# A change to a kernel

A Trainium2 kernel in raw Bass. Each change is traced through the code before it is run; then its result is given, and at the end why.

## The inputs

From the reference program:

~~~python
D_MODEL = 1024
BATCH = 1
SEQ = 1024
DEPTH = 1
CHUNK = 64
Q_BLOCK = 128
HEAD_DIM = 64
NORM_EPS = 1e-6
DA_HEADS = 4
DA_QK_WIDTH = DA_HEADS * 2 * HEAD_DIM
DA_V_WIDTH = DA_HEADS * 2 * HEAD_DIM
SW_HEADS = 8
SW_KV_HEADS = 2
SW_WINDOW = 128
SW_PREV_CHUNKS = SW_WINDOW // CHUNK - 1
SW_Q_WIDTH = SW_HEADS * HEAD_DIM
SW_KV_WIDTH = SW_KV_HEADS * HEAD_DIM
SSM_INNER = D_MODEL
SSM_HEAD_DIM = 64
SSM_HEADS = SSM_INNER // SSM_HEAD_DIM
SSM_GROUPS = 2
SSM_STATE = 128
SSM_CONV = 4
SSM_CONV_DIM = SSM_INNER + 2 * SSM_GROUPS * SSM_STATE
MLP_HIDDEN = 4 * D_MODEL
N_BRANCHES = 3
IN_SPLITS = (DA_QK_WIDTH, DA_QK_WIDTH, DA_V_WIDTH,
             SW_Q_WIDTH, SW_KV_WIDTH, SW_KV_WIDTH,
             SSM_INNER, SSM_CONV_DIM, SSM_HEADS,
             N_BRANCHES * D_MODEL)
D_IN_PROJ = sum(IN_SPLITS)
BRANCH_WIDTHS = (DA_V_WIDTH, SW_Q_WIDTH, SSM_INNER)
BRANCH_IN = sum(BRANCH_WIDTHS)
N_ALIBI_HEADS = SW_HEADS + DA_HEADS
SW_SLOPES = ALIBI_SLOPES[:SW_HEADS]
~~~

The reference program's inputs, by name, type and shape:

~~~text
x: float32 [1, 1024, 1024]
c: float32 [1, 1024]
ada_w: float32 [1, 1024, 6144]
ada_b: float32 [1, 6144]
norm_mix_g: float32 [1, 1024]
w_in: float32 [1, 1024, 7952]
da_lambda_q1: float32 [1, 64]
da_lambda_k1: float32 [1, 64]
da_lambda_q2: float32 [1, 64]
da_lambda_k2: float32 [1, 64]
da_subln_g: float32 [1, 128]
sw_sinks: float32 [1, 8]
ssm_conv_w: float32 [1, 4, 1536]
ssm_conv_b: float32 [1, 1536]
ssm_dt_bias: float32 [1, 16]
ssm_A_log: float32 [1, 16]
ssm_D: float32 [1, 16]
ssm_norm_g: float32 [1, 1024]
w_branch: float32 [1, 2048, 1024]
w_out: float32 [1, 1024, 1024]
norm_mlp_g: float32 [1, 1024]
w_mlp1: float32 [1, 1024, 4096]
w_mlp2: float32 [1, 4096, 1024]
final_norm_g: float32 [1024]
~~~

## The kernel

This version passes the check below. Parts that the changes do not touch are left out, as marked.

~~~python
from contextlib import ExitStack, contextmanager
import numpy as np
import concourse.bass as bass
from concourse import mybir
F32 = mybir.dt.float32
F32R = mybir.dt.float32r
ALU = mybir.AluOpType
ACT = mybir.ActivationFunctionType
P = 128
T = 1024
D = 1024
KT = D // P
NT = T // P
HALF = 512
# ... lines 15 to 17 left out
GROUPS = 2
GH = 8
HD = 64
HEADS = GROUPS * GH
# ... lines 22 to 28 left out
N_AB = N_DT + 1
N_SSM = N_AB + 3 * KT
N_C = N_SSM + 10 * GROUPS
# ... lines 32 to 44 left out
K_ID, K_TRI, K_ALL = 0, P, 2 * P
# ... lines 46 to 50 left out
    def mark(self, ins):
        ins.then_inc(self.sem, 1)
        self.k += 1
# ... lines 54 to 64 left out
def build(nc, x_in, c_in, ada_in, w_in, par_in, con_in, da_tab, sw_tab, lam_v, out):
    with ExitStack() as ctx:
        def sb(name, shape, dt=F32):
            return ctx.enter_context(nc.sbuf_tensor(name, shape, dt))
        def sem(name):
            return ctx.enter_context(nc.semaphore(name))
        h_hi = sb("h_hi", [P, KT, T], F32R)
        h_lo = sb("h_lo", [P, KT, T], F32R)
        u_hi = sb("u_hi", [P, KT, T], F32R)
        u_lo = sb("u_lo", [P, KT, T], F32R)
# ... lines 75 to 103 left out
        dtm = tile[:, 12, :].rearrange("p (n x) -> p n x", n=8)
        id_ = con[:, K_ID:K_ID + P]
        tri = con[:, K_TRI:K_TRI + P]
        acc = [ctx.enter_context(nc.psum_tensor(f"acc{i}", [P, T], F32)) for i in range(2)]
        wk = [ctx.enter_context(nc.psum_tensor(f"wk{i}", [P, T], F32)) for i in range(2)]
        bank = [wk[0][:, 0:HALF], wk[0][:, HALF:T], wk[1][:, 0:HALF], wk[1][:, HALF:T]]
# ... lines 110 to 112 left out
        S = {}
# ... lines 114 to 134 left out
        acc_free = [S["acc_free0"], S["acc_free1"]]
# ... lines 136 to 139 left out
        def _(sp):
            sp.dma_start(par[:], par_in).then_inc(S["par_in"], 16)
            sp.dma_start(tile[:, 11, 0:4 * HD], lam_v).then_inc(S["lam_in"], 16)
# ... lines 143 to 162 left out
        def _(pool):
            def split(b, n, trip, first):
                pool.wait_ge(w_in_s[b], trip * 16 + 16)
                if not first:
                    pool.wait_ge(S["block_done"], n - 1)
# ... lines 168 to 170 left out
                pool.tensor_tensor(flat(w_lo[b][:]), raw[:, b], flat(w_hi[b][:].bitcast(F32)),
                                   ALU.subtract).then_inc(S["split_ready"], 1)
# ... lines 173 to 179 left out
        def _(pe):
            def step(b, pair, k, rhs_hi, rhs_lo, psum=None):
                if k == 0:
                    pe.wait_ge(S["split_ready"], pair * 2 + b + 1)
                    pe.wait_ge(acc_free[b], pair + 1)
                mm = terms(b, k, rhs_hi, rhs_lo, k, acc[b], k == 0, k == KT - 1)
                if k == KT - 1:
                    mm.then_inc(S["block_done"], 1)
            def terms(b, k, rhs_hi, rhs_lo, kr, psum, first, last):
                for t, (w, r) in enumerate(((w_hi, rhs_hi), (w_hi, rhs_lo), (w_lo, rhs_hi))):
                    for half in range(2):
                        cols = slice(half * HALF, (half + 1) * HALF)
                        mm = pe.matmul(psum[:, cols], w[b][:, k, :], r[:, kr, cols],
                                       start=first and t == 0, stop=last and t == 2)
                return mm
            def dense(b, pair, rhs_hi, rhs_lo, moving=None):
                pe.wait_ge(S["split_ready"], pair * 2 + b + 1)
                pe.wait_ge(acc_free[b], pair + 1)
                for k in range(KT):
                    if moving is not None:
                        pe.wait_ge(moving[0], moving[1] + k + 1)
                    mm = terms(b, k, rhs_hi, rhs_lo, k, acc[b], k == 0, k == KT - 1)
                mm.then_inc(S["block_done"], 1)
            def row_means(total, signal, at=0, psum=None):
                for c in range(NT):
                    mm = pe.matmul((psum or bank[3])[:, at + c:at + c + 1], total[:, c * P:(c + 1) * P], ones[:, 0:1],
                                   start=True, stop=True)
                mm.then_inc(signal, 1)
            def broadcast(signal, psum=None):
                for c in range(NT):
                    mm = pe.matmul((psum or wk[0])[:, c * P:(c + 1) * P], rstd[:, c:c + 1].to_broadcast([P, P]), id_,
                                   start=True, stop=True)
                mm.then_inc(signal, 1)
            def modulation(b, slot, trip):
                pe.wait_ge(ada_s[slot], trip * 16 + 16)
                for k in range(KT):
                    mm = pe.matmul(bank[2][:, b:b + 1], tile[:, 8 + slot, k * P:(k + 1) * P], c_sb[:, k:k + 1],
                                   start=k == 0, stop=k == KT - 1)
                mm.then_inc(S["mod_done"], 1)
# ... lines 219 to 226 left out
            def turn_v(b, triple):
                pe.wait_ge(S["qkv_ready"], triple * 3 + 1)
                for j in range(NT):
                    mm = pe.transpose(acc[b][:, j * P:(j + 1) * P], tile[:, 10, j * P:(j + 1) * P], id_)
                mm.then_inc(S["v_turned"], 1)
# ... lines 232 to 235 left out
            def da_head(t, s):
                head = t * 2 + s
                kt, qt, vt = (0, 11)[s], (1, 2)[s], (3, 12)[s]
                done = [0]
                def steps(count):
                    for _ in range(count):
                        n = 3 * (s + 1) + done[0] // KT
                        step(n % 2, t * 3 + n // 2, done[0] % KT, h_hi, h_lo)
                        done[0] += 1
                def scores(i, m):
# ... lines 246 to 248 left out
                    for lo in range(0, (i + 1) * P, HALF):
                        hi = min(lo + HALF, (i + 1) * P)
                        mm = pe.matmul(wk[0][:, lo:hi], tile[rows, qt, i * P:(i + 1) * P], tile[rows, kt, lo:hi],
                                       start=True, stop=True)
                    mm.then_inc(S["scored"], 1)
                def turn(i, half):
# ... lines 255 to 259 left out
                    for j in range(4 * half, min(4 * half + 4, i + 1)):
                        mm = pe.transpose(bank[2][:, (j % 4) * P:(j % 4 + 1) * P], tile[:, src, j * P:(j + 1) * P], id_)
                    mm.then_inc(S["turned"], 1)
                def attend(i, half):
# ... lines 264 to 267 left out
                    for j in range(4 * half, min(4 * half + 4, i + 1)):
                        at = (n % 2) * HALF + (j % 4) * P
                        mm = pe.matmul(bank[3][:, (i % 4) * P:(i % 4 + 1) * P], tile[:, vt, j * P:(j + 1) * P],
                                       tile[:, 9, at:at + P], start=j == 0, stop=j == i)
                    mm.then_inc(S["pv_done"], 1)
# ... lines 273 to 304 left out
            def sw_pair(t, s):
                j = t * 2 + s
                qt = (1, 2)[s]
                done = [0]
                def steps(count):
                    for _ in range(count):
                        n = N_SW + 3 + s
                        step(n % 2, t + n // 2, done[0], h_hi, h_lo)
                        done[0] += 1
                def scores(i):
# ... lines 315 to 317 left out
                    for g in range(2):
                        rows = slice(g * HD, (g + 1) * HD)
                        mm = pe.matmul(bank[g][:, 256 - w:256], tile[rows, qt, i * P:(i + 1) * P],
                                       tile[rows, 0, lo:lo + w], start=True, stop=True)
                    mm.then_inc(S["sw_scored"], 1)
                def turn(i):
                    pe.wait_ge(S["sw_weighted"], j * NT + i + 1)
                    pe.wait_ge(S["sw_turned_sb"], j * NT + i + 1)
                    for g in range(2):
                        for kb in range(0 if i else 1, 2):
                            at = (g * 2 + kb) * P
                            src = (i % 2) * HALF + g * 256 + kb * P
                            mm = pe.transpose(bank[2][:, at:at + P], tile[:, 5 + (i % 4) // 2, src:src + P], id_)
                    mm.then_inc(S["sw_turned"], 1)
                def attend(i):
# ... lines 333 to 335 left out
                    for g in range(2):
                        rows = slice(g * HD, (g + 1) * HD)
                        for kb in range(0 if i else 1, 2):
                            jj = i - 1 + kb
                            at = (i % 2) * HALF + (g * 2 + kb) * P
                            mm = pe.matmul(bank[3][rows, (i % 4) * P:(i % 4 + 1) * P],
                                           tile[:, 3, jj * P + g * HD:jj * P + (g + 1) * HD],
                                           tile[:, 9, at:at + P], start=kb == (0 if i else 1), stop=kb == 1)
                    mm.then_inc(S["sw_out"], 1)
                steps(2)
                pe.wait_ge(S["sw_qkv"], j + 1)
                for i in range(NT):
# ... lines 348 to 353 left out
                    if i == 4:
                        pe.wait_ge(S["da_sq"], j * 2 + 2)
                        row_means(tile[:, 8, :], S["da_ms"], 0, acc[s])
                        row_means(tile[:, 12, :], S["da_ms"], NT, acc[s])
# ... lines 358 to 360 left out
                broadcast(S["da_bcast"], acc[s])
# ... lines 362 to 366 left out
            with pe.Fori(0, SW_PAIRS // 2) as t:
# ... lines 368 to 371 left out
            for c in range(NT):
                mm = pe.transpose(bank[0][:, c * HEADS:(c + 1) * HEADS], tile[0:HEADS, 1, c * P:(c + 1) * P], id_[0:HEADS, 0:HEADS])
            mm.then_inc(S["dt_turned"], 1)
            pe.wait_ge(S["sw_turned_sb"], SW_PAIRS * NT + 1)
            with pe.Fori(0, KT // 2) as t:
                for s in range(2):
                    for q in range(3):
                        n = N_AB + 3 * s + q
                        pair = t * 3 + n // 2
                        if q < 2:
                            dense(n % 2, pair, h_hi, h_lo)
                        else:
                            pe.wait_ge(S["split_ready"], pair * 2 + n % 2 + 1)
                            pe.wait_ge(S["ab_free"], t * 2 + s + 1)
                            for k in range(KT):
                                mm = terms(n % 2, k, u_hi, u_lo, k, wk[0] if k < 4 else acc[n % 2],
                                           k % 4 == 0, k % 4 == 3)
                                if k == 3:
                                    pe.wait_ge(acc_free[n % 2], pair + 1)
                            mm.then_inc(S["block_done"], 1)
                    for q in range(4):
                        pe.wait_ge(ada_s[q % 2], t * 64 + (8 + 2 * s + q // 2) * 16 + 16)
                        for k in range(KT):
                            mm = pe.matmul(bank[2][:, bass.ds(t * 8 + (16 + 4 * s + q), 1)],
                                           tile[:, 8 + q % 2, k * P:(k + 1) * P], c_sb[:, k:k + 1],
                                           start=k == 0, stop=k == KT - 1)
                        mm.then_inc(S["mod_done"], 1)
            pe.wait_ge(S["dt_da"], 1)
            pe.wait_ge(S["ab_free"], KT + 1)
            a_tok = dtm[:, 0, :]
            pe.matmul(bank[1][:, 0:P], a_tok, tri, start=True, stop=True)
# ... lines 403 to 415 stand in the diff
                        pe.wait_ge(S["btok_ready"], g * NT + c)
                        pe.wait_ge(S["g_masked"], g * NT + c)
                    for j in range(4):
                        mm = pe.transpose(bank[0][:, j * P:(j + 1) * P], tile[:, j, cols], id_)
                    mm.then_inc(S["x_turned"], 1)
# ... lines 421 to 454 stand in the diff
                    dense(n % 2, t + n // 2, u_hi, u_lo, (S["merged_ready"], 0) if s == 0 else None)
            pe.wait_ge(S["x1_sum"], KT)
            row_means(tile[:, 11, :], S["n2_ms"])
            pe.wait_ge(S["n2_rstd"], 1)
            broadcast(S["n2_bcast"])
            with pe.Fori(0, QUARTERS) as q4:
                with pe.Fori(0, KT // 2) as t:
                    for s in range(2):
                        n = N_MLP + s
                        dense(n % 2, q4 * 8 + t + n // 2, h_hi, h_lo, (S["n2_ready"], 0) if s == 0 else None)
                with pe.Fori(0, KT // 2) as t:
                    for s in range(2):
                        n = N_MLP + 8 + s
                        dense(n % 2, q4 * 8 + t + n // 2, u_hi, u_lo, (S["hid_ready"], q4 * 8) if s == 0 else None)
            pe.wait_ge(S["f_sum"], KT)
            row_means(tile[:, 11, :], S["f_ms"])
            pe.wait_ge(S["f_rstd"], 1)
            broadcast(S["f_bcast"])
        @block.scalar
        def _(act):
            act.sem_inc(S["o_saved"], 16)
            act.sem_inc(S["merged_saved"], 16)
            def root(width, signal):
                act.activation(rms[:, 1, 0:NT], rms[:, 0, 0:NT], ACT.Sqrt, bias=eps[:, 0:1], scale=1.0 / width
                               ).then_inc(signal, 1)
            for k in range(KT):
                act.wait_ge(x_in_s[k // 2], 16)
                if k >= 2:
                    act.wait_ge(S["sq_used"], k - 1)
                act.activation(tile[:, 10 + 2 * (k % 2), :], xres[k], ACT.Square).then_inc(S["sq_ready"], 1)
            act.wait_ge(S["lam_dots"], 2)
            act.activation(lam[:, 2:4], lam[:, 0:2], ACT.Exp).then_inc(S["lam_exps"], 1)
            act.wait_ge(S["root_ready"], 1)
            root(D, S["root_ready"])
            for k in range(KT):
                act.wait_ge(S["h_scaled"], k + 1)
                act.activation(h_hi[:, k, :], xres[k], ACT.Identity, bias=mod[:, k:k + 1]).then_inc(S["h_hi_ready"], 1)
            def triple_v(b, triple):
                act.wait_ge(S["block_done"], triple * 3 + 1)
                act.activation(tile[:, 10, :], acc[b][:], ACT.Copy).then_inc(S["qkv_ready"], 1)
            def triple_v_tok(b, dst, triple):
                act.wait_ge(S["v_turned"], triple + 1)
                act.activation(tile[:, dst, :], acc[b][:], ACT.Copy).then_inc(S["v_tok"], 1)
                act.wait_ge(S["v_tok"], triple + 1)
                act.sem_inc(acc_free[b], 1)
            def triple_kq(b, q, dst, triple):
                act.wait_ge(S["block_done"], triple * 3 + q + 1)
                act.activation(tile[:, dst, :], acc[b][:], ACT.Copy).then_inc(S["qkv_ready"], 1)
                act.wait_ge(S["qkv_ready"], triple * 3 + q + 1)
                act.sem_inc(acc_free[b], 1)
# ... lines 505 to 509 left out
            def da_head(s, head):
# ... lines 511 to 552 left out
                act.dma_start(o_d[bass.ds(head, 1)].rearrange("a p t -> (a p) t"), tile[:, 10, :]).then_inc(S["o_saved"], 16)
# ... lines 554 to 556 left out
            act.sem_inc(S["sw_qkv"], 1)
            act.sem_inc(S["sw_turned_sb"], 1)
            act.wait_ge(S["o_saved"], 16 * DA_HEADS + 16)
            with act.Fori(0, SW_PAIRS // 2) as t:
                for s in range(2):
# ... lines 562 to 567 left out
                    def exps(i):
# ... lines 569 to 574 left out
                        cols = slice(2 * (i % 4), 2 * (i % 4) + 2)
                        act.activation(swe[:, cols], swd[:, cols], ACT.Exp).then_inc(S["sw_exped"], 1)
# ... lines 577 to 584 left out
                    def out_hi(half):
                        act.wait_ge(S["sw_out"], j * NT + 4 * half + 4)
                        act.activation(u_hi[:, bass.ds(j + 4, 1), half * HALF:(half + 1) * HALF].rearrange("p a t -> p (a t)"),
                                       bank[3], ACT.Copy).then_inc(S["sw_hi"], 1)
                    for i in range(NT):
# ... lines 590 to 592 left out
                        if i == 2:
                            act.wait_ge(S["da_clipped"], j * 2 + 2)
                            act.activation(tile[:, 8, :], tile[:, 8, :], ACT.Square).then_inc(S["da_sq"], 1)
                            act.activation(tile[:, 12, :], tile[:, 10, :], ACT.Square, scale=2.0 ** -30).then_inc(S["da_sq"], 1)
# ... lines 597 to 601 left out
                    act.wait_ge(S["block_done"], j + N_SW + 4)
                    act.activation(tile[:, (2, 1)[s], :], acc[n % 2][:], ACT.Copy).then_inc(S["sw_qkv"], 1)
                    act.wait_ge(S["sw_qkv"], j + 2)
                    act.sem_inc(acc_free[n % 2], 1)
# ... lines 606 to 609 left out
                    act.activation(u_hi[:, bass.ds(j, 1), :].rearrange("p a t -> p (a t)"), tile[:, 12, :], ACT.Copy
                                   ).then_inc(S["da_hi"], 1)
            act.wait_ge(S["dt_abs"], 1)
            act.activation(dtm[:, 2, :], dtm[:, 1, :], ACT.Exp, scale=-1.0)
            act.activation(exp_a[:], par[:, C_ALOG:C_ALOG + HEADS], ACT.Exp).then_inc(S["dt_exp"], 1)
            with act.Fori(0, KT // 2) as t:
                for s in range(2):
                    m = t * 2 + s
                    for q in range(4):
                        b = 4 * s + q
                        act.wait_ge(S["mod_done"], t * 8 + (16 + b - 1))
                        act.dma_start(tile[:, 8 + q % 2, :], ada_in[bass.ds(t * 8 + (16 + b), 1)].rearrange("a p c -> (a p) c")
                                      ).then_inc(ada_s[q % 2], 16)
                        if q < 2:
                            n = N_AB + 3 * s + q
                            act.wait_ge(S["block_done"], m * 3 + (N_AB + q + 1))
                            if q == 0:
                                act.wait_ge(S["gates_free"], m + 1)
                            act.activation(tile[:, q, :], acc[n % 2][:], ACT.Sigmoid).then_inc(S["gate_ready"], 1)
                            act.wait_ge(S["gate_ready"], m * 2 + q + 1)
                            act.sem_inc(acc_free[n % 2], 1)
                    act.wait_ge(S["merged_out"], m + 1)
                    act.dma_start(merged_d[bass.ds(m, 1)].rearrange("a p t -> (a p) t"), tile[:, 4 + s, :]
                                  ).then_inc(S["merged_saved"], 16)
            act.wait_ge(S["cs_ready"], 1)
            act.activation(dtm[:, 5, :], bank[1][:, 2 * P:3 * P], ACT.Exp)
            act.activation(dtm[:, 1, :], bank[1][:, 0:P], ACT.Copy).then_inc(S["cs_copied"], 1)
            act.wait_ge(S["cs_copied"], 1)
            act.dma_start(cs_d, dtm[:, 1, :]).then_inc(S["cs_saved"], 16)
            act.wait_ge(S["dt_diff"], 1)
            act.activation(dtm[:, 6, :], dtm[:, 6, :], ACT.Exp).then_inc(S["dt_decays"], 1)
            act.wait_ge(S["cs_saved"], 16)
            with act.Fori(0, GROUPS) as g:
                def load_sums(c):
                    act.dma_start(tile[:, 6 + c % 2, :],
                                  cs_d[bass.ds(g * GH + c * HEADS, GH), :].rearrange("r l -> (r l)").partition_broadcast(P)
                                  ).then_inc(S["csb_in"], 16)
                for q in range(6):
                    dst = tile[:, (4, 5, 0, 1, 2, 3)[q], :]
                    act.wait_ge(S["block_done"], g * 10 + (N_SSM + q + 1))
                    if q == 0:
                        act.wait_ge(S["z_used"], g * 10 + 1)
                    act.activation(dst, acc[(q + 1) % 2][:], ACT.Identity, bias=gpar[:, 5 * q + 4:5 * q + 5],
# ... lines 653 to 687 stand in the diff
                    act.wait_ge(S["ssm_scaled"], g * 4 + j + 1)
                    act.activation(u_hi[:, bass.ds(g * 4 + j, 1), :].rearrange("p a t -> p (a t)"), tile[:, j, :], ACT.Copy
                                   ).then_inc(S["ssm_hi"], 1)
            act.wait_ge(S["merged_saved"], 16 * KT + 16)
            act.wait_ge(S["z_used"], 21)
            with act.Fori(0, KT // 2) as t:
                for s in range(2):
                    m = t * 2 + s
                    act.wait_ge(S["c_free"], m + 1)
                    act.dma_start(tile[:, 10 + s, :], merged_d[bass.ds(m, 1)].rearrange("a p t -> (a p) t")
                                  ).then_inc(merged_s[s], 16)
                    act.wait_ge(S["block_done"], m * 2 + (N_C + 1))
                    act.activation(tile[:, 8 + s, :], acc[1][:], ACT.Sigmoid).then_inc(S["c_gate"], 1)
                    act.wait_ge(S["c_gate"], m + 1)
                    act.sem_inc(acc_free[1], 1)
            for k in range(KT):
                act.wait_ge(S["merged_all"], KT)
                act.activation(u_hi[:, k, :], tile[:, k, :], ACT.Copy).then_inc(S["merged_hi"], 1)
            for k in range(KT):
                act.wait_ge(S["merged_ready"], k + 1)
                act.dma_start(tile[:, k, :], x_in[k]).then_inc(S["x2_in"], 16)
            for k in range(KT):
                act.wait_ge(S["x1_ready"], k + 1)
                if k >= 2:
                    act.wait_ge(S["x1_sum"], k - 1)
                act.activation(tile[:, 10 + 2 * (k % 2), :], xres[k], ACT.Square).then_inc(S["x1_sq"], 1)
            act.wait_ge(S["n2_root"], 1)
            root(D, S["n2_root"])
            for k in range(KT):
                act.wait_ge(S["n2_scaled"], k + 1)
                act.activation(h_hi[:, k, :], tile[:, 8 + k % 2, :], ACT.Identity, bias=mod[:, 24 + k:25 + k]
                               ).then_inc(S["n2_hi"], 1)
            with act.Fori(0, QUARTERS) as q4:
                with act.Fori(0, KT // 2) as t:
                    for s in range(2):
                        b = (N_MLP + s) % 2
                        m = q4 * 8 + t * 2 + s
                        act.wait_ge(S["block_done"], q4 * 16 + t * 2 + (N_MLP + s + 1))
                        act.wait_ge(S["relu_free"], m + 1)
                        act.activation(tile[:, 8 + s, :], acc[b][:], ACT.Relu).then_inc(S["hid_relu"], 1)
                        act.wait_ge(S["hid_relu"], m + 1)
                        act.sem_inc(acc_free[b], 1)
                        act.wait_ge(S["hid_sq"], m + 1)
                        act.activation(u_hi[:, bass.ds(t * 2 + s, 1), :].rearrange("p a t -> p (a t)"), tile[:, 10 + s, :], ACT.Copy
                                       ).then_inc(S["hid_hi"], 1)
            for k in range(KT):
# ... lines 734 to 736 left out
                act.activation(tile[:, 10 + 2 * (k % 2), :], xres[k], ACT.Square).then_inc(S["f_sq"], 1)
# ... lines 738 to 744 left out
        def _(dve):
            own = Steps(dve, S["dve_own"])
            dve.sem_inc(S["gates_free"], 1)
            dve.sem_inc(S["c_free"], 2)
            dve.sem_inc(S["relu_free"], 2)
            def squares_sum(first_wait, used, base=0):
                for k in range(KT):
# ... lines 752 to 755 left out
                    else:
                        dve.wait_ge(used, base + k)
                        dve.tensor_tensor(tile[:, 11, :], tile[:, 11, :], src, ALU.add).then_inc(used, 1)
            def factor(ms, root, inverse, n):
                dve.wait_ge(ms, n + 1)
                dve.tensor_copy(rms[:, 0, :], bank[3][:, 0:NT]).then_inc(root, 1)
                dve.wait_ge(root, n * 2 + 2)
                dve.reciprocal(rstd[:], rms[:, 1, :]).then_inc(inverse, 1)
            dve.memset(ones[:], 1.0).then_inc(acc_free[0], 1)
            dve.memset(eps[:], EPS).then_inc(acc_free[1], 1)
# ... lines 766 to 799 left out
            def da_head(head):
                def bias(i, m):
# ... lines 802 to 807 left out
                    dve.tensor_tensor_reduce(tile[:, (5, 6, 7, 8)[col], 0:w], wk[0][:, 0:w], tile[:, 4, T - w:T], SCALE, NEG,
                                             ALU.add, ALU.max, mxp[:, col:col + 1]).then_inc(S["biased"], 1)
                    dve.wait_ge(S["biased"], head * 16 + 2 * i + m + 1)
                    dve.tensor_scalar(mx[:, col:col + 1], mxp[:, col:col + 1], -1.0, None, ALU.mult).then_inc(S["negmax"], 1)
                def weigh(i):
# ... lines 813 to 820 left out
                    dve.scalar_tensor_tensor(out=p0, in0=p0, scalar=rc[:, col:col + 1], in1=p1,
                                             op0=ALU.mult, op1=ALU.add).then_inc(S["weighted"], 1)
# ... lines 823 to 835 left out
            dve.sem_inc(S["sw_biased"], 1)
            dve.sem_inc(S["sw_split"], 1)
            dve.sem_inc(S["da_hi"], 1)
            def sw_pair(s, j):
                def soften(i):
# ... lines 841 to 853 left out
                    cols = slice(2 * (i % 4), 2 * (i % 4) + 2)
# ... lines 855 to 860 left out
                def weigh(i):
                    cols = slice(2 * (i % 4), 2 * (i % 4) + 2)
# ... lines 863 to 899 left out
                dst = bass.ds(j, 1)
# ... lines 901 to 910 left out
            def factor_da(j):
                dve.wait_ge(S["da_ms"], j * 2 + 2)
                s1, s2 = rms[:, 0, :], rms[:, 1, :]
                big, low, fac = rms[:, 2, :], rms[:, 3, :], rms[:, 4, :]
# ... lines 915 to 927 left out
                dve.tensor_tensor(rms[:, 0, :], low, s2, ALU.add).then_inc(S["da_root"], 1)
# ... lines 929 to 963 left out
            dve.scalar_tensor_tensor(out=heads(dtm[:, 0, :]), in0=heads(dt_), scalar=-1.0,
                                     in1=exp_a[:].unsqueeze(1).to_broadcast([P, NT, HEADS]),
                                     op0=ALU.mult, op1=ALU.mult).then_inc(S["dt_da"], 1)
            dve.sem_inc(S["ab_free"], 1)
            with dve.Fori(0, KT // 2) as t, own.loop(t, 4, KT // 2):
                for s in range(2):
# ... lines 970 to 972 left out
                    dve.wait_ge(S["block_done"], m * 3 + (N_AB + 3))
                    own.mark(dve.tensor_tensor(tile[:, 2, :], tile[:, 0, :], wk[0][:], ALU.mult))
                    own.mark(dve.tensor_tensor(tile[:, 3, :], tile[:, 1, :], acc[b][:], ALU.mult))
                    own.settle()
                    dve.sem_inc(acc_free[b], 1)
                    dve.sem_inc(S["ab_free"], 1)
                    dve.sem_inc(S["gates_free"], 1)
                    dve.wait_ge(S["merged_saved"], t * 32 + 16)
                    dve.tensor_tensor(tile[:, 4 + s, :], tile[:, 2, :], tile[:, 3, :], ALU.add).then_inc(S["merged_out"], 1)
                    dve.wait_ge(S["merged_out"], m + 1)
            dve.wait_ge(S["mod_done"], 48)
            dve.tensor_tensor(mod[:, 16:48], bank[2][:, 16:48], par[:, C_ADAB + 16:C_ADAB + 48], ALU.add
                              ).then_inc(S["mod_rest"], 1)
            dve.wait_ge(S["mod_rest"], 1)
            own.mark(dve.scalar_tensor_tensor(out=a_mlp[:], in0=mod[:, 32:40], scalar=1.0,
                                              in1=par[:, C_GMLP:C_GMLP + 8], op0=ALU.add, op1=ALU.mult))
            dve.wait_ge(S["cs_copied"], 1)
            own.mark(dve.tensor_copy(dtm[:, 7, :], bank[1][:, P:2 * P]))
            own.settle()
            dve.tensor_tensor(dtm[:, 6, :], bank[1][:, 2 * P:3 * P], dtm[:, 7, :], ALU.subtract).then_inc(S["dt_diff"], 1)
            dve.wait_ge(S["dt_decays"], 1)
            own.mark(dve.tensor_tensor(dtm[:, 6, :], dtm[:, 6, :], dt_, ALU.mult))
            own.settle()
            dve.sem_inc(S["cs_copied"], 1)
            with dve.Fori(0, GROUPS) as g, own.loop(g, 14 + NT + 4, GROUPS):
                own.mark(dve.tensor_copy(gpar[:, 0:30], par[:, bass.ds(g * 30 + C_CONV, 30)]))
                own.mark(dve.tensor_copy(gpar[:, 30:34], par[:, bass.ds(g * 4 + C_D, 4)]))
                own.settle()
                dve.sem_inc(S["z_used"], 1)
                for q in range(6):
                    dst = tile[:, (4, 5, 0, 1, 2, 3)[q], :]
                    src = acc[(q + 1) % 2]
                    dve.wait_ge(S["conv_first"], g * 6 + q + 1)
                    for tap in (2, 1, 0):
                        lag = 3 - tap
                        ins = dve.scalar_tensor_tensor(out=dst[:, lag:T], in0=src[:, 0:T - lag],
                                                       scalar=gpar[:, 5 * q + tap:5 * q + tap + 1], in1=dst[:, lag:T],
                                                       op0=ALU.mult, op1=ALU.add)
                        if tap:
                            own.mark(ins)
                            own.settle()
                        else:
                            ins.then_inc(S["conv_done"], 1)
# ... lines 1016 to 1048 stand in the diff
                                                 in1=bank[3][:, j * P:(j + 1) * P], op0=ALU.mult, op1=ALU.add
                                                 ).then_inc(S["y_taken"], 1)
                    own.mark(dve.tensor_tensor(byhead(tile[:, 11, 0:HALF]), byhead(tile[:, 11, 0:HALF]),
                                               dtm[:, 5, now].unsqueeze(2).to_broadcast([P, GH, HD]), ALU.mult))
                    own.settle()
# ... lines 1054 to 1070 stand in the diff
                for j in range(5):
                    if j < 4:
                        dve.scalar_tensor_tensor(out=tile[:, j, :], in0=tile[:, j, :],
                                                 scalar=par[:, bass.ds(g * 4 + (C_GSSM + j), 1)], in1=wk[0][:],
                                                 op0=ALU.mult, op1=ALU.mult).then_inc(S["ssm_scaled"], 1)
                    if j:
                        dve.wait_ge(S["ssm_hi"], g * 4 + j)
                        dst = bass.ds(g * 4 + j - 1, 1)
                        dve.tensor_tensor(u_lo[:, dst, :].rearrange("p a t -> p (a t)"), tile[:, j - 1, :],
                                          u_hi[:, dst, :].rearrange("p a t -> p (a t)").bitcast(F32), ALU.subtract
                                          ).then_inc(S["y_split"], 1)
                dve.wait_ge(S["y_split"], g * 4 + 4)
                for _n in range(5):
                    dve.sem_inc(S["z_used"], 1)
            dve.sem_inc(S["z_used"], 1)
            with dve.Fori(0, KT // 2) as t, own.loop(t, 2, KT // 2):
                for s in range(2):
                    m = t * 2 + s
                    dve.wait_ge(S["c_gate"], m + 1)
                    dve.wait_ge(S["block_done"], m * 2 + (N_C + 2))
                    own.mark(dve.tensor_tensor(tile[:, 8 + s, :], tile[:, 8 + s, :], acc[0][:], ALU.mult))
                    own.settle()
                    dve.sem_inc(acc_free[0], 1)
                    dve.wait_ge(merged_s[s], t * 16 + 16)
                    dst = tile[:, bass.ds(m, 1), :].rearrange("p a t -> p (a t)")
                    dve.tensor_tensor(dst, tile[:, 8 + s, :], tile[:, 10 + s, :], ALU.add).then_inc(S["merged_all"], 1)
                    dve.wait_ge(S["merged_all"], m + 1)
                    dve.sem_inc(S["c_free"], 1)
            for k in range(KT):
                dve.wait_ge(S["merged_hi"], k + 1)
                dve.tensor_tensor(u_lo[:, k, :], tile[:, k, :], u_hi[:, k, :].bitcast(F32), ALU.subtract
                                  ).then_inc(S["merged_ready"], 1)
            for k in range(KT):
                b = (N_OUT + k) % 2
                dve.wait_ge(S["block_done"], N_OUT + k + 1)
                dve.wait_ge(S["x2_in"], 16 * KT)
                dve.scalar_tensor_tensor(out=xres[k], in0=acc[b][:], scalar=mod[:, 16 + k:17 + k], in1=xres[k],
                                         op0=ALU.mult, op1=ALU.add).then_inc(S["x1_ready"], 1)
                dve.wait_ge(S["x1_ready"], k + 1)
                dve.sem_inc(acc_free[b], 1)
# ... lines 1111 to 1114 left out
                else:
                    dve.wait_ge(S["x1_sum"], k)
                    dve.tensor_tensor(tile[:, 11, :], tile[:, 11, :], src, ALU.add).then_inc(S["x1_sum"], 1)
# ... lines 1118 to 1131 left out
            with dve.Fori(0, QUARTERS) as q4:
                with dve.Fori(0, KT // 2) as t:
                    for s in range(2):
# ... lines 1135 to 1139 left out
                        dve.sem_inc(S["relu_free"], 1)
                        dst = bass.ds(t * 2 + s, 1)
# ... lines 1142 to 1145 left out
                with dve.Fori(0, KT // 2) as t:
                    for s in range(2):
                        b = (N_MLP + 8 + s) % 2
                        m = q4 * 8 + t * 2 + s
                        dve.wait_ge(S["block_done"], q4 * 16 + t * 2 + (N_MLP + 8 + s + 1))
                        xk = tile[:, bass.ds(t * 2 + s, 1), :].rearrange("p a t -> p (a t)")
                        dve.scalar_tensor_tensor(out=xk, in0=acc[b][:], scalar=mod[:, bass.ds(t * 2 + (40 + s), 1)], in1=xk,
                                                 op0=ALU.mult, op1=ALU.add).then_inc(S["x2_ready"], 1)
                        dve.wait_ge(S["x2_ready"], m + 1)
                        dve.sem_inc(acc_free[b], 1)
# ... lines 1156 to 1184 left out
def kernel(**inputs):
# ... lines 1186 to 1188 left out
    cols = lambda v: v.reshape(-1, P).T
# ... lines 1190 to 1199 left out
    pair = lambda v, ax: np.concatenate([np.take(v, range(64 * h, 64 * h + 64), ax) for j in range(4) for h in (j, j + 4)], ax)
# ... lines 1201 to 1254 left out
~~~

## The check

Each version is built for the chip and then run in the instruction-level simulator with its race detector on. The run must end, and the outputs must be finite and agree with the reference within bounds. A version can fail by a data race, a semaphore race, a deadlock, NaN or inf, wrong values, a read of memory that it has not written, or a refusal by the build. The simulator fills memory that was never written with NaN and refuses most reads of bytes that still belong to an earlier tile.

## Change 1, to the kernel above

~~~diff
--- before.py
+++ after.py
@@ -403,13 +403,16 @@
             pe.matmul(bank[1][:, P:2 * P], tri, a_tok, start=True, stop=True)
             pe.matmul(bank[1][:, 2 * P:3 * P], ones[:].to_broadcast([P, P]), a_tok, start=True, stop=True
                       ).then_inc(S["cs_ready"], 1)
-            with pe.Fori(0, GROUPS) as g:
-                for q in range(6):
-                    dense((q + 1) % 2, g * 5 + (N_SSM + q) // 2, h_hi, h_lo)
-                pe.wait_ge(S["conv_silu"], g * 6 + 6)
-                pe.wait_ge(S["cs_copied"], 2)
-                pe.wait_ge(S["mod_rest"], 1)
-                for c in range(NT):
+            def dense_and_norm(b, pair, g):
+                for k in range(KT):
+                    step(b, pair, k, h_hi, h_lo)
+                    if k == 3:
+                        pe.wait_ge(S["ssm_sq"], g * 4 + 4)
+                        row_means(tile[:, 10, :], S["ssm_ms"])
+                pe.wait_ge(S["ssm_rstd"], g + 1)
+                broadcast(S["ssm_bcast"])
+            for g in range(GROUPS):
+                def turn_chunk(c):
                     cols = slice(c * P, (c + 1) * P)
                     if c:
                         pe.wait_ge(S["xd_ready"], g * 16 + 2 * c)
@@ -421,34 +424,69 @@
                     pe.transpose(bank[1][:, 0:P], tile[:, 4, cols], id_)
                     pe.matmul(bank[1][:, P:2 * P], tile[:, 4, cols], tile[:, 5, cols], start=True, stop=True
                               ).then_inc(S["g_ready"], 1)
+                def chunk_state(c):
                     pe.wait_ge(S["xd_ready"], g * 16 + 2 * c + 2)
                     pe.wait_ge(S["btok_ready"], g * NT + c + 1)
+                    pe.wait_ge(S["state_ready"], g * (NT + 1) + c + 1)
+                    pe.matmul(bank[2][:, :], tile[:, 11, HALF:HALF + P], tile[:, 12, 0:HALF], start=True, stop=True
+                              ).then_inc(S["s_ready"], 1)
+                def chunk_out(c):
+                    pe.wait_ge(S["m_ready"], g * 16 + 2 * c + 2)
+                    pe.wait_ge(S["state_ready"], g * (NT + 1) + c + 1)
                     if c:
-                        pe.wait_ge(S["state_ready"], g * (NT + 1) + c + 1)
                         pe.wait_ge(S["y_taken"], g * NT * 4 + 4 * c)
-                    else:
-                        pe.wait_ge(S["state_ready"], g * (NT + 1) + 1)
-                    pe.matmul(bank[2][:, :], tile[:, 11, HALF:HALF + P], tile[:, 10, HALF:T], start=True, stop=True
-                              ).then_inc(S["s_ready"], 1)
-                    pe.wait_ge(S["m_ready"], g * 16 + 2 * c + 2)
                     for r in range(GH):
                         rows = slice((r % 2) * HD, (r % 2 + 1) * HD)
                         o = bank[3][rows, (r // 2) * P:(r // 2 + 1) * P]
-                        pe.matmul(o, tile[:, 10, r * HD:(r + 1) * HD], tile[:, 8, r * P:(r + 1) * P],
+                        xd = (c % 2) * HALF + r * HD
+                        pe.matmul(o, tile[:, 10, xd:xd + HD], tile[:, 6 + c % 2, r * P:(r + 1) * P],
                                   start=True, stop=False)
-                        mm = pe.matmul(o, tile[:, 11, r * HD:(r + 1) * HD], tile[:, 9, r * P:(r + 1) * P],
+                        mm = pe.matmul(o, tile[:, 11, r * HD:(r + 1) * HD], tile[:, 8 + c % 2, r * P:(r + 1) * P],
                                        start=False, stop=True)
                     mm.then_inc(S["y_ready"], 1)
-                for q in range(6, 10):
-                    dense((q + 1) % 2, g * 5 + (N_SSM + q) // 2, h_hi, h_lo)
-                pe.wait_ge(S["ssm_sq"], g * 4 + 4)
-                row_means(tile[:, 7, :], S["ssm_ms"])
-                pe.wait_ge(S["ssm_rstd"], g + 1)
-                broadcast(S["ssm_bcast"])
-            with pe.Fori(0, KT // 2) as t:
-                for s in range(2):
-                    dense(1, t * 2 + (N_C // 2 + s), h_hi, h_lo)
-                    dense(0, t * 2 + (N_C // 2 + 1 + s), u_hi, u_lo, (S["y_split"], 0) if s == 0 else None)
+                done = [0]
+                def steps(count):
+                    for _ in range(count):
+                        n = N_SSM + 10 * g + 6 + done[0] // KT
+                        step(n % 2, n // 2, done[0] % KT, h_hi, h_lo)
+                        done[0] += 1
+                n = N_SSM + 10 * g
+                if g:
+                    dense_and_norm(n % 2, n // 2, g - 1)
+                else:
+                    dense(n % 2, n // 2, h_hi, h_lo)
+                for n in range(n + 1, n + 6):
+                    dense(n % 2, n // 2, h_hi, h_lo)
+                steps(5)
+                if g:
+                    pe.wait_ge(S["ssm_scaled"], g * 4)
+                else:
+                    pe.wait_ge(S["cs_copied"], 2)
+                    pe.wait_ge(S["mod_rest"], 1)
+                pe.wait_ge(S["conv_silu"], g * 6 + 6)
+                turn_chunk(0)
+                chunk_state(0)
+                for c in range(NT):
+                    if c + 1 < NT:
+                        turn_chunk(c + 1)
+                    chunk_out(c)
+                    steps(1)
+                    if c + 1 < NT:
+                        chunk_state(c + 1)
+                    steps(1 if c < 3 else 0)
+                assert done[0] == 2 * KT
+                for n in range(N_SSM + 10 * g + 8, N_SSM + 10 * g + 10):
+                    dense(n % 2, n // 2, h_hi, h_lo)
+            def merge_c(m, t, first):
+                n = N_C + 2 * m
+                if first:
+                    dense_and_norm(n % 2, n // 2, GROUPS - 1)
+                else:
+                    dense(n % 2, t + n // 2, h_hi, h_lo)
+                dense((n + 1) % 2, t + (n + 1) // 2, u_hi, u_lo, (S["y_split"], 0) if first else None)
+            merge_c(0, 0, True)
+            with pe.Fori(0, KT - 1) as t:
+                merge_c(1, t, False)
             with pe.Fori(0, KT // 2) as t:
                 for s in range(2):
                     n = N_OUT + s
@@ -653,35 +691,39 @@
                                    scale=gpar[:, 5 * q + 3:5 * q + 4]).then_inc(S["conv_first"], 1)
                     act.wait_ge(S["conv_done"], g * 6 + q + 1)
                     act.activation(dst, dst, ACT.Silu).then_inc(S["conv_silu"], 1)
-                load_sums(0)
-                for c in range(NT):
+                def prepare(c):
                     csb = tile[:, 6 + c % 2, :]
+                    if c >= 2:
+                        act.wait_ge(S["y_ready"], g * NT + c - 1)
+                    if c:
+                        load_sums(c)
                     act.wait_ge(S["csb_in"], g * 128 + 16 * c + 16)
-                    if c:
-                        act.wait_ge(S["y_ready"], g * NT + c)
-                    act.activation(tile[:, 9, :], csb, ACT.Exp).then_inc(S["e_ready"], 1)
+                    act.activation(tile[:, 8 + c % 2, :], csb, ACT.Exp).then_inc(S["e_ready"], 1)
                     act.wait_ge(S["g_ready"], g * NT + c + 1)
                     if c:
                         act.wait_ge(S["s_ready"], g * NT + c)
                     act.activation(tile[:, 11, HALF:HALF + P], bank[1][:, 0:P], ACT.Copy).then_inc(S["btok_ready"], 1)
                     act.wait_ge(S["diff_ready"], g * NT + c + 1)
-                    if c + 1 < NT:
-                        load_sums(c + 1)
-                    act.activation(tile[:, 8, :], tile[:, 8, :], ACT.Relu, scale=-1.0).then_inc(S["relu_ready"], 1)
+                    act.activation(csb, csb, ACT.Relu, scale=-1.0).then_inc(S["relu_ready"], 1)
                     act.wait_ge(S["relu_ready"], g * NT + c + 1)
-                    act.activation(tile[:, 8, :], tile[:, 8, :], ACT.Exp, scale=-1.0).then_inc(S["l_ready"], 1)
-                for j in range(4):
-                    act.wait_ge(S["block_done"], g * 10 + (N_SSM + 6 + j + 1))
+                    act.activation(csb, csb, ACT.Exp, scale=-1.0).then_inc(S["l_ready"], 1)
+                load_sums(0)
+                for c in range(NT):
+                    prepare(c)
+                act.wait_ge(S["y_ready"], g * NT + NT - 1)
+                for j in range(5):
+                    if j < 4:
+                        if j == 2:
+                            act.wait_ge(S["y_ready"], g * NT + NT)
+                        act.wait_ge(S["block_done"], g * 10 + (N_SSM + 6 + j + 1))
+                        act.activation(tile[:, (8, 6, 9, 7)[j], :], acc[(j + 1) % 2][:], ACT.Silu).then_inc(S["z_silu"], 1)
+                        act.wait_ge(S["z_silu"], g * 4 + j + 1)
+                        act.sem_inc(acc_free[(j + 1) % 2], 1)
                     if j:
                         act.wait_ge(S["z_used"], g * 10 + j + 1)
-                    act.activation(tile[:, 9, :], acc[(j + 1) % 2][:], ACT.Silu).then_inc(S["z_silu"], 1)
-                    act.wait_ge(S["z_silu"], g * 4 + j + 1)
-                    act.sem_inc(acc_free[(j + 1) % 2], 1)
-                    act.wait_ge(S["z_used"], g * 10 + j + 2)
-                    if j:
-                        act.wait_ge(S["ssm_sq"], g * 4 + j)
-                    dst = tile[:, 8 if j else 7, :]
-                    act.activation(dst, tile[:, j, :], ACT.Square).then_inc(S["y_gated"], 1)
+                        if j > 2:
+                            act.wait_ge(S["ssm_sq"], g * 4 + j - 1)
+                        act.activation(tile[:, 10 if j == 1 else 11, :], tile[:, j - 1, :], ACT.Square).then_inc(S["y_gated"], 1)
                 act.wait_ge(S["ssm_root"], g * 2 + 1)
                 root(HALF, S["ssm_root"])
                 for j in range(4):
@@ -1016,33 +1058,44 @@
                     dve.wait_ge(S["conv_done"], g * 6 + q + 1)
                     dve.sem_inc(acc_free[(q + 1) % 2], 1)
                 dve.memset(tile[:, 11, 0:HALF], 0.0).then_inc(S["state_ready"], 1)
+                byhead = lambda ap: ap.rearrange("p (h x) -> p h x", h=GH)
+                def prepare(c):
+                    now = bass.ds(g * GH + c * HEADS, GH)
+                    csb = tile[:, 6 + c % 2, :]
+                    dve.wait_ge(S["x_turned"], g * NT + c + 1)
+                    if c:
+                        dve.wait_ge(S["s_ready"], g * NT + c)
+                    if c >= 2:
+                        dve.wait_ge(S["y_ready"], g * NT + c - 1)
+                    for dst, fac in ((tile[:, 10, (c % 2) * HALF:(c % 2 + 1) * HALF], 4), (tile[:, 12, 0:HALF], 6)):
+                        dve.tensor_tensor(byhead(dst), byhead(bank[0]),
+                                          dtm[:, fac, now].unsqueeze(2).to_broadcast([P, GH, HD]), ALU.mult
+                                          ).then_inc(S["xd_ready"], 1)
+                    dve.wait_ge(S["btok_ready"], g * NT + c + 1)
+                    if c:
+                        dve.wait_ge(S["m_ready"], g * 16 + 2 * c)
+                    dve.tensor_tensor(tile[:, 11, HALF + P:HALF + 2 * P], bank[1][:, P:2 * P], tri, ALU.mult
+                                      ).then_inc(S["g_masked"], 1)
+                    dve.wait_ge(S["e_ready"], g * NT + c + 1)
+                    dve.tensor_tensor(byhead(csb), byhead(csb), dtm[:, 7, now].unsqueeze(2).to_broadcast([P, GH, P]),
+                                      ALU.subtract).then_inc(S["diff_ready"], 1)
+                def finish(c):
+                    csb, e_row = tile[:, 6 + c % 2, :], tile[:, 8 + c % 2, :]
+                    dve.tensor_tensor(byhead(e_row), byhead(e_row),
+                                      tile[:, 5, c * P:(c + 1) * P].unsqueeze(1).to_broadcast([P, GH, P]), ALU.mult
+                                      ).then_inc(S["m_ready"], 1)
+                    dve.wait_ge(S["l_ready"], g * NT + c + 1)
+                    dve.wait_ge(S["g_masked"], g * NT + c + 1)
+                    dve.tensor_tensor(byhead(csb), byhead(csb),
+                                      tile[:, 11, HALF + P:HALF + 2 * P].unsqueeze(1).to_broadcast([P, GH, P]), ALU.mult
+                                      ).then_inc(S["m_ready"], 1)
+                prepare(0)
+                finish(0)
                 for c in range(NT):
                     cols = slice(c * P, (c + 1) * P)
                     now = bass.ds(g * GH + c * HEADS, GH)
-                    byhead = lambda ap: ap.rearrange("p (h x) -> p h x", h=GH)
-                    csb = tile[:, 6 + c % 2, :]
-                    dve.wait_ge(S["csb_in"], g * 128 + 16 * c + 16)
-                    if c:
-                        dve.wait_ge(S["y_ready"], g * NT + c)
-                    dve.tensor_tensor(byhead(tile[:, 8, :]), byhead(csb), dtm[:, 7, now].unsqueeze(2).to_broadcast([P, GH, P]),
-                                      ALU.subtract).then_inc(S["diff_ready"], 1)
-                    dve.wait_ge(S["x_turned"], g * NT + c + 1)
-                    for n, fac in ((0, 4), (1, 6)):
-                        dve.tensor_tensor(byhead(tile[:, 10, n * HALF:(n + 1) * HALF]), byhead(bank[0]),
-                                          dtm[:, fac, now].unsqueeze(2).to_broadcast([P, GH, HD]), ALU.mult
-                                          ).then_inc(S["xd_ready"], 1)
-                    dve.wait_ge(S["btok_ready"], g * NT + c + 1)
-                    dve.tensor_tensor(tile[:, 11, HALF + P:HALF + 2 * P], bank[1][:, P:2 * P], tri, ALU.mult
-                                      ).then_inc(S["g_masked"], 1)
-                    dve.wait_ge(S["e_ready"], g * NT + c + 1)
-                    dve.tensor_tensor(byhead(tile[:, 9, :]), byhead(tile[:, 9, :]),
-                                      tile[:, 5, cols].unsqueeze(1).to_broadcast([P, GH, P]), ALU.mult
-                                      ).then_inc(S["m_ready"], 1)
-                    dve.wait_ge(S["l_ready"], g * NT + c + 1)
-                    dve.wait_ge(S["g_masked"], g * NT + c + 1)
-                    dve.tensor_tensor(byhead(tile[:, 8, :]), byhead(tile[:, 8, :]),
-                                      tile[:, 11, HALF + P:HALF + 2 * P].unsqueeze(1).to_broadcast([P, GH, P]), ALU.mult
-                                      ).then_inc(S["m_ready"], 1)
+                    if c + 1 < NT:
+                        prepare(c + 1)
                     dve.wait_ge(S["y_ready"], g * NT + c + 1)
                     for j in range(4):
                         dve.scalar_tensor_tensor(out=tile[:, j, cols], in0=tile[:, j, cols], scalar=gpar[:, 30 + j:31 + j],
@@ -1054,17 +1107,19 @@
                     dve.tensor_tensor(tile[:, 11, 0:HALF], tile[:, 11, 0:HALF], bank[2][:, :], ALU.add
                                       ).then_inc(S["state_ready"], 1)
                     dve.wait_ge(S["state_ready"], g * (NT + 1) + c + 2)
+                    if c + 1 < NT:
+                        finish(c + 1)
                 dve.wait_ge(S["y_taken"], g * 32 + 32)
                 for j in range(4):
                     dve.wait_ge(S["z_silu"], g * 4 + j + 1)
-                    own.mark(dve.tensor_tensor(tile[:, j, :], tile[:, j, :], tile[:, 9, :], ALU.mult))
+                    own.mark(dve.tensor_tensor(tile[:, j, :], tile[:, j, :], tile[:, (8, 6, 9, 7)[j], :], ALU.mult))
                     own.settle()
                     dve.sem_inc(S["z_used"], 1)
                     dve.wait_ge(S["y_gated"], g * 4 + j + 1)
                     if j == 0:
                         dve.sem_inc(S["ssm_sq"], 1)
                     else:
-                        dve.tensor_tensor(tile[:, 7, :], tile[:, 7, :], tile[:, 8, :], ALU.add).then_inc(S["ssm_sq"], 1)
+                        dve.tensor_tensor(tile[:, 10, :], tile[:, 10, :], tile[:, 11, :], ALU.add).then_inc(S["ssm_sq"], 1)
                         dve.wait_ge(S["ssm_sq"], g * 4 + j + 1)
                 factor(S["ssm_ms"], S["ssm_root"], S["ssm_rstd"], g)
                 dve.wait_ge(S["ssm_bcast"], g + 1)
~~~

### Trace

1. The hunks, in order.
- PE 1: adds `dense_and_norm` (`row_means` on tile 10 into bank[3], `broadcast` into wk[0]); the group loop is unrolled; `turn_chunk`.
- PE 2: `chunk_state` reads `tile[:, 12, 0:HALF]`; `chunk_out` reads tiles 10, 6+c%2, 8+c%2; the z blocks 6 and 7 are stepped between chunks; `merge_c`.
- ACT: `prepare(c)` works in place on csb, with Exp into tile 8+c%2; Silu goes into tiles 8, 6, 9, 7; Square into 10 or 11.
- DVE 1: `prepare` and `finish`, software-pipelined; writes tile 10 halves and `tile[:, 12, 0:HALF]`.
- DVE 2: `finish(c + 1)`; gating tiles; the sum goes into tile 10.

2. Block numbering. N_SSM is odd, from `(q + 1) % 2` together with `(N_SSM + q) // 2`, so `n % 2` equals `(q+1)%2`. Steps: 5 + 8 + 3 = 16 = 2·KT, so the assert holds. N_C is odd. `merge_c(0)` uses b=1, pair N_C//2, then b=0, pair N_C//2+1. `merge_c(1, t)` uses pair t + N_C//2 + 1 on b=1 and t + N_C//2 + 2 on b=0, which should serve m = t+1. In the old loop, m used pairs N_C//2+m and N_C//2+1+m, and these match. Inside `step` the split_ready index is pair*2+b+1, the same as in `dense`.

3. Does tile 12 alias `dtm`? The printed line is `dtm = tile[:, 12, :].rearrange("p (n x) -> p n x", n=8)`. With T = 1024, each slot is 128 columns, so `tile[:, 12, 0:HALF]` covers dtm slots 0 to 3. The uses of these slots are `a_tok = dtm[:, 0]`, slot 1 (dt scratch, then copy of the sums, source of the `cs_d` DMA), and slots 2 and 3 (dt scratch). The chunk loop reads slots 4, 5, 6 and 7, at columns 512 and up, so there is no overlap with live factors. The definition of `dt_` is left out; its last printed read is before the group loop on DVE, settled by `own.settle()`.

4. Are the earlier readers of slots 0 to 3 ordered before the first write in DVE `prepare(0)`?
- PE reads of a_tok end at `cs_ready`, before `x_turned` in PE order.
- The DMA `act.dma_start(cs_d, dtm[:, 1, :])` is closed by `act.wait_ge(S["cs_saved"], 16)`. ACT later raises `conv_silu`, PE waits on it and raises `x_turned`, and DVE waits on that. The chain is complete.
- Later writes for c ≥ 1 wait on `s_ready` g*8+c, the reader `chunk_state(c-1)`. For g=1, c=0, `x_turned` 9 follows `chunk_state(7)` of group 0 on PE, and the Trainium skill, "TensorE: Matmul & The Clock Gate", states that matmuls complete in program order.

5. Is there a deadlock in the chunk pipeline?
- PE runs turn0, state0, turn1, out0, step, state1, turn2, out1, and so on.
- turn(c+1) waits for xd_ready 2c+2, btok c+1 and g_masked c+1, all from prepare(c).
- DVE prepare(1) needs x_turned 2, s_ready 1, btok 2, m_ready 2 and e_ready 2. ACT prepare(1) gives btok 2 after g_ready 2 and s_ready 1. All are met before out0.
- out0 needs m_ready 2, from finish(0).
- state1 needs state_ready 2, raised after y_ready 1.
- DVE prepare(2) comes after finish(1) and needs s_ready 2, x_turned 3, y_ready 1 and btok 3. finish(1) needs l_ready 2, from ACT prepare(1) after diff_ready 2.
- out1 needs m_ready 4 and y_taken 4. Trip 7 needs y_ready 6 and s_ready 7, both issued earlier on PE.

No cycle is found.

6. Does `steps(5)` stall? Block 6 uses acc[1], pair (N_SSM+6)//2, freed by DVE after conv q=4. That is reachable. Block 7 begins at done=8: 5 steps, then 2 at c=0 gives 7, and at c=1 the second step has done=8. It uses acc[0], freed after conv q=5. Blocks 8 and 9 need ACT Silu j=0 and j=1, which come after prepare(7) and y_ready 7.

ACT at j=1 waits for z_used g*10+2. DVE gives it after y_taken 32 and z_silu 1, which does not depend on block 8. At j=2 ACT waits for block 8, whose acc was freed at j=0. The chain completes.

7. csb reuse and the `csb_in` count.
- `load_sums(c)` into tile 6+c%2 follows y_ready c-1, the reader `chunk_out(c-2)`.
- Each load is issued after ACT waited for the previous count, so only one DMA is in flight on `csb_in`.
- Group 1's `load_sums(0)` follows ACT's waits on `ssm_scaled`, which come after DVE's gating read of tile 6. Group 0's follows `cs_saved`.
- `load_sums(1)` of group 1 writes tile 7, covered the same way.
- DVE no longer waits on `csb_in`, but `e_ready` follows ACT's wait on it, and it also orders the in-place subtract after the Exp read.

8. Same-engine neighbours.
- DVE `finish(0)` rewrites tile 8 after `e_ready`.
- The g_masked write for c+1 overwrites the mask read by finish(c). This is closed by `dve.wait_ge(S["m_ready"], g * 16 + 2 * c)`. For g=1, c=0, DVE has waited for y_ready 8, which follows m_ready 16.
- ACT Exp into tile 8+c%2 follows y_ready c-1.
- Silu into 8 and 6 (chunk 6) follows y_ready 7; into 9 and 7 it follows y_ready 8.

9. PSUM banks.
- bank[2]: state(c+1) waits for state_ready c+2, raised by the add that reads bank[2]. The wait on `s_ready` before that add is in left-out or unprinted lines. In the new order state(c) precedes out(c), so `y_ready` c+1 covers it.
- bank[3]: out(c) waits for y_taken 4c.
- State in tile 11: out(c) waits for state_ready c+1, and DVE scales the state after y_ready c+1.
- bank[1]: ACT reads it, then DVE after btok, as separated by that wait.

10. The norm moved into `dense_and_norm`.
- For g=1, block 0 needs acc[1], freed at ACT j=2 of group 0. `row_means` waits for ssm_sq 4, and `factor` then reads bank[3].
- `broadcast` writes wk[0], which is banks 0 and 1, last read at chunk 7, before ssm_sq.
- `turn_chunk(0)` of group 1 waits for ssm_scaled 4 before overwriting wk[0].
- ACT conv q=0 waits for z_used 11. Counting gives 1+4+5 = 10, plus 1 at the start of group 1.
- Group 1 xd writes to tile 10 follow `row_means` through x_turned.

11. Square into tiles 10 and 11.
- j=1 writes all of tile 10 after z_used 2, which follows y_taken 32 and so out(7).
- j=2 writes all of tile 11 after z_used 3. DVE's last state add was waited on (state_ready 9) before that.
- j=3 waits for ssm_sq 2 and j=4 for ssm_sq 3, the adds that read tile 11.
- Group 1's memset of tile 11 follows ssm_sq waits on DVE.

12. `merge_c(0)`. Block N_C on acc[1] completes before the norm ends. ACT sigmoid waits for z_used 21. `dense(u…)` waits for y_split k+1 up to 8, which needs ssm_bcast 2, issued just before. In later trips with no `moving` wait, y_split is already at 8. The tile 10 load of merged_d follows z_used 21, after ssm_ms.

13. Weighing. No fault follows from the printed lines. The riskiest new access is the write to `tile[:, 12, 0:HALF]` over dtm slots 0 to 3. It is closed by `act.wait_ge(S["cs_saved"], 16)` through conv_silu and x_turned, and by the s_ready wait. The forecast is a pass, with a residual chance of a race in so large a reordering.

Verdict before the run: it passes the check (chance of passing: 66 in 100).

### Result

The version passed the check.

## Why change 1 passed

A near version failed with a data race:

~~~text
RaceCondition: Single-core race (core 0)
WRITE(tile) without proper synchronization with prior op READ(tile) which is DVE instruction #788, but this WRITE is only synchronized with DVE instructions through #786.
Prior Instruction I-6999 : DVE TensorTensor wait:S[g_masked]>=R[DVE_tmp_6969] out=[dt.float32@tile_set+6144:[[13312, 128], [1, 1024]]] in=[dt.float32@tile_set+6144:[[13312, 128], [1, 1024]], dt.float32@tile_set+11904:[[13312, 128], [0, 8], [1, 128]]] op=AluOpType.mult  update:S[m_ready]++1
[cut]
~~~

From that version to this one:

~~~diff
--- before.py
+++ after.py
@@ -1073,4 +1073,6 @@
                                           ).then_inc(S["xd_ready"], 1)
                     dve.wait_ge(S["btok_ready"], g * NT + c + 1)
+                    if c:
+                        dve.wait_ge(S["m_ready"], g * 16 + 2 * c)
                     dve.tensor_tensor(tile[:, 11, HALF + P:HALF + 2 * P], bank[1][:, P:2 * P], tri, ALU.mult
                                       ).then_inc(S["g_masked"], 1)
~~~

The mask buffer `tile[:, 11, HALF + P:HALF + 2 * P]` is single, and the change moves its write (`prepare(c + 1)`) ahead of other work, directly after `finish(c)`, which reads it. In the kernel above, `dve.wait_ge(S["y_ready"], g * NT + c)` stood before that write, and y_ready followed m_ready on PE. The change drops that wait for the pair; `dve.wait_ge(S["m_ready"], g * 16 + 2 * c)` replaces it, since `finish(c - 1)` brings m_ready to exactly that count.

In the near version's message, the prior read I-6999 waits on g_masked and updates m_ready: the second instruction of `finish`. It has 13312 elements per row (13 × 1024), writes at 6144 (tile 6, even chunk) and reads at 11904 = 11·1024 + 640, the mask. The writer is cut; it is likely the `g_masked` write, the one line the added wait guards.

The rule comes from the message: a write must be synchronized with an earlier read, and DVE queue order did not count. The Trainium skill, "VectorE: DVE Perf Modes", measures stale data for same-engine read-after-write; it does not say this for write-after-read. The chip was not run.

The trace in hindsight. The forecast was right. Step 8 decided it: it named the mask overwrite and the m_ready wait, exactly the line the near version lacked. Step 13 ranked the tile 12 write riskiest instead; that access held too.

Step 6 is right that "at c=1 the second step has done=8": steps use done 0–4, then 5 and 6 at c=0, 7 and 8 at c=1, and its conclusion stands. Step 9 has one false sentence: no wait on `s_ready` stands in left-out or unprinted lines before the state add, because every line from the `y_ready` wait to that add is printed. In the changed code the `s_ready` wait is in `prepare(c + 1)`, and `y_ready` c+1 covers the read as well, so step 9's conclusion stands.

Step 2 inferred odd N_SSM and N_C, and step 3 rested on the left-out `dt_`. The pass settles these and the residual race doubt in the simulator only.

To carry over. When a loop is software-pipelined so that the next trip's prepare stage follows this trip's finish stage, check each single-buffered scratch region for a semaphore wait that covers its last read, or an explicit drain, before its next write, even when both run on VectorE.
